# A change to a kernel

A Trainium2 kernel in Tile for eight cores. Each change is traced through the code before it is run; then its result is given, and at the end why.

## The inputs

From the reference program:

~~~python
D_MODEL = 1024
BATCH = 1
SEQ = 1024
DEPTH = 1
HEAD_DIM = 64
FOX_HEADS = 8
NSA_HEADS = 8
NSA_KV_GROUPS = 2
NSA_REP = NSA_HEADS // NSA_KV_GROUPS
CMP_BLOCK = 32
CMP_STRIDE = 16
CMP_HIDDEN = 256
SLC_BLOCK = 64
SLC_TOPK = 16
WINDOW = 512
Q_BLOCK = 128
REL_BUCKETS = 32
REL_MAX_DIST = 128
D_FF = 4 * D_MODEL
RMS_EPS = 1e-6
NEG_INF = -1e30
FORCED_SCORE = 1e4
SCALE = HEAD_DIM ** -0.5
FOX_W = FOX_HEADS * HEAD_DIM
NSA_W = NSA_HEADS * HEAD_DIM
KV_W = NSA_KV_GROUPS * HEAD_DIM
IN_SPLITS = (FOX_W, FOX_W, FOX_W, FOX_HEADS,
             NSA_W, KV_W, KV_W, KV_W, KV_W, KV_W, KV_W, 3 * NSA_HEADS,
             D_MODEL, D_MODEL)
IN_WIDTH = sum(IN_SPLITS)
kernel_name = "hybrid_fox_nsa_gated_block"
_drawn_inputs = setup_float32
def setup_float32(seed: int = 0) -> dict:
    key = jax.random.key(0)
    ks = jax.random.split(key, 20)
    def w(k, shape, fan_in):
        return jax.random.normal(k, shape, jnp.float32) * fan_in ** -0.5
    def gain(k, shape):
        return 1.0 + 0.05 * jax.random.normal(k, shape, jnp.float32)
    nrm = lambda k, shape: jax.random.normal(k, shape, jnp.float32)
    L = DEPTH
    return {
        "x": nrm(ks[0], (BATCH, SEQ, D_MODEL)),
        "rel_bias_table": 0.5 * nrm(ks[1], (REL_BUCKETS, NSA_HEADS)),
        "g_attn": gain(ks[2], (L, D_MODEL)),
        "w_in": w(ks[3], (L, D_MODEL, IN_WIDTH), D_MODEL),
        "b_forget": 3.0 + 0.5 * nrm(ks[4], (L, FOX_HEADS)),
        "cmp_pe_k": 0.5 * nrm(ks[5], (L, CMP_BLOCK, HEAD_DIM)),
        "cmp_w1_k": w(ks[6], (L, CMP_BLOCK * HEAD_DIM, CMP_HIDDEN), CMP_BLOCK * HEAD_DIM),
        "cmp_w2_k": w(ks[7], (L, CMP_HIDDEN, HEAD_DIM), CMP_HIDDEN),
        "cmp_pe_v": 0.5 * nrm(ks[8], (L, CMP_BLOCK, HEAD_DIM)),
        "cmp_w1_v": w(ks[9], (L, CMP_BLOCK * HEAD_DIM, CMP_HIDDEN), CMP_BLOCK * HEAD_DIM),
        "cmp_w2_v": w(ks[10], (L, CMP_HIDDEN, HEAD_DIM), CMP_HIDDEN),
        "w_br_fox": w(ks[11], (L, FOX_W, D_MODEL), FOX_W),
        "w_br_nsa": w(ks[12], (L, NSA_W, D_MODEL), NSA_W),
        "w_out": w(ks[13], (L, D_MODEL, D_MODEL), D_MODEL),
        "g_mlp": gain(ks[14], (L, D_MODEL)),
        "w_ff1": w(ks[15], (L, D_MODEL, D_FF), D_MODEL),
        "w_ff2": w(ks[16], (L, D_FF, D_MODEL), D_FF),
        "g_final": gain(ks[17], (D_MODEL,)),
    }
def setup_float32(seed=0):
    import zlib
    import numpy as np
    out = dict(_drawn_inputs(seed))
    spreads = {}
    factors = {'g_attn': 3.498, 'cmp_pe_k': 7.772}
    for name, (base, spread) in spreads.items():
        noise = np.random.default_rng([zlib.crc32(name.encode()), seed]).standard_normal(out[name].shape)
        drawn = base * np.exp(spread * noise) if base else spread * noise
        out[name] = __import__('jax').numpy.asarray(drawn.astype(out[name].dtype))
    for name, factor in factors.items():
        out[name] = (out[name] * factor).astype(out[name].dtype)
    return out
def setup_inputs():
    return {k: jnp.asarray(v).astype(jnp.bfloat16) for k, v in setup_float32(0).items()}
~~~

## The kernel

This version passes the check below. Parts that the changes do not touch are left out, as marked.

~~~python
import contextlib
import math
import numpy as np
import ml_dtypes
import concourse.bass as bass
from concourse import mybir
from concourse.libnrt import PhysicalAddress, get_dma_mask_from_physical, logical_to_physical_core_id
F32 = mybir.dt.float32
BF = mybir.dt.bfloat16
AF = mybir.ActivationFunctionType
OP = mybir.AluOpType
AX = mybir.AxisListType.X
ALL = ("core_a", "core_b", "hbm")
GROUPS = [list(range(8))]
A2A = "R p S f -> S p R f"
EPS = 1e-6
NEG = -1e30
# ... lines 18 to 32 left out
def _constants():
# ... lines 34 to 42 left out
    ident = np.eye(128, dtype=np.float32)
    flip = ident[::-1].copy()
    causal = np.where(q[None, :] <= q[:, None], 0.0, NEG)
    edge = np.where(q[None, :] > q[:, None], 0.0, NEG)
    pack = np.concatenate([ident, flip, causal, edge], axis=1).astype(bf)
    tri = (q[:, None] <= q[None, :]).astype(np.float32)
    packf = np.concatenate([tri, np.ones((128, 128), np.float32)], axis=1).astype(bf)
    return oh.astype(bf), pack, packf
def kernel(tc, ins, outs):
    nc = tc.nc
    pinned = set()
    class Ordered:
        def __init__(self, engine):
            self.engine = engine
        def __getattr__(self, name):
            f = getattr(self.engine, name)
            def call(*a, **k):
                r = f(*a, **k)
                if self in pinned:
# ... lines 62 to 68 stand in the diff
    packf_d = nc.inline_tensor(packf_np, name="c_packf")
    line_d = nc.dram_tensor("bias_line", [1, NT], BF)
    SYNC = mybir.DependencyInfo(mybir.DependencyClass.Sync, mybir.DependencyReason.DATA)
    gate = [None]
    def load(out, in_):
        d = sp.dma_start(out=out, in_=in_)
        for after in gate[0] or ():
            tc.add_manual_dep(d.ins, after, SYNC, reason="loads behind the exchange")
        return d
    def a2a(out, in_, pattern):
        with tc.collective(replica_groups=GROUPS, shared_outs=[out], sems=1) as cc:
            inc = cc.remote_dma_broadcast_einops(out, in_, remote_sem=cc.sems[0], rearrange=pattern)
            gate[0] = [tc.keep_in_program_order(g.memset(flag[:], 0.0)).ins.name]
            cc.wait_inc(cc.sems[0], inc, acquire=[out])
# ... lines 83 to 86 left out
    def to_partner(out, in_, stream):
        with tc.collective(replica_groups=GROUPS, shared_outs=[out], sems=1, stream=stream) as cc:
# ... lines 89 to 91 left out
            gate[0] = [tc.keep_in_program_order(g.memset(flag[:], 0.0)).ins.name]
            cc.wait_inc(cc.sems[0], 16, acquire=[out])
    def to_first(outs_, ins_):
        k = len(outs_)
        with tc.collective(replica_groups=GROUPS, shared_outs=outs_, sems=k, stream="first") as cc:
# ... lines 97 to 106 left out
    with (
        tc.sbuf_pool(name="w", bufs=6) as wp,
        tc.sbuf_pool(name="c", bufs=1) as cp,
        tc.sbuf_pool(name="a", bufs=3) as ap_,
        tc.psum_pool(name="pS", bufs=2) as pS,
        tc.psum_pool(name="pT", bufs=2) as pT,
        tc.psum_pool(name="pM", bufs=1) as pM,
        tc.psum_pool(name="pF", bufs=1) as pF,
    ):
# ... lines 116 to 122 left out
        ep = es.enter_context(tc.sbuf_pool(name="e", bufs=1))
# ... lines 124 to 128 left out
        s.preload_act_table_set("natural_log_exp_and_others")
        v.memset(tbl[:], 1.0)
        sp.dma_start(out=x[:], in_=ins["x"][0])
        sp.dma_start(out=pack[:], in_=pack_d[:, :])
# ... lines 133 to 135 left out
        ident, flip, causal, edge = (pack[:, i * 128:(i + 1) * 128] for i in range(4))
# ... lines 137 to 142 left out
        sp.dma_start(out=ohx[:], in_=oh_d[:, :])
# ... lines 144 to 150 left out
        packf = ep.tile([128, 256], BF, name="packf")
        g.dma_start(out=packf[:], in_=packf_d[:, :])
# ... lines 153 to 159 left out
        g.dma_start(out=w2[:, 0, :, 0:64], in_=ins["cmp_w2_k"][0].rearrange("(k p) n -> p k n", p=128))
        g.dma_start(out=w2[:, 1, :, 0:64], in_=ins["cmp_w2_v"][0].rearrange("(k p) n -> p k n", p=128))
        flag = cp.tile([1, 1], F32, name="flag")
        eps = cp.tile([128, 1], F32, name="eps")
        v.memset(eps[:], EPS)
        one = cp.tile([128, 1], F32, name="one")
        v.memset(one[:], 1.0)
        send1 = ep.tile([128, 8, S1], BF, name="send1")
        v.memset(send1[64:128, :, 0:128], 0.0)
        v.memset(send1[:, :, 320:392], 1.0)
        send2 = ep.tile([128, 8, S2], BF, name="send2")
        g.memset(send2[:, :, 320:328], 1.0)
        R1z = ep.tile([128, 512], BF, name="R1z")
# ... lines 173 to 193 stand in the diff
        hid = cp.tile([128, 4, 128], BF, name="hid")
        VB = cp.tile([128, 128], BF, name="VB")
        chl = cp.tile([128, 8, 128], BF, name="chl")
        ident2 = cp.tile([128, 128], BF, name="ident2")
        v.tensor_scalar(out=ident2[:], in0=ident, scalar1=2.0, scalar2=None, op0=OP.mult)
        gT = pM.tile([128, 8], BF, name="M")
        pe.transpose(gT[:], gst[:], ident[0:8, 0:8])
        gcol = cp.tile([128, 8], F32, name="gcol")
        v.tensor_copy(out=gcol[:], in_=gT[:])
        lc = pM.tile([128, 16], F32, name="M")
        for j in range(16):
            pe.matmul(lc[:, j:j + 1], ohx[:, j * 128:(j + 1) * 128], tbl[:], start=True, stop=True)
        lcb = ep.tile([128, 16], BF, name="lcb")
        v.tensor_copy(out=lcb[:], in_=lc[:])
        lr = pM.tile([16, 128], BF, name="M")
        pe.transpose(lr[:], lcb[:], ident)
# ... lines 210 to 224 left out
        s.activation(out=rs[:], in_=ssq[:], func=AF.Ln, scale=1.0 / 1024, bias=eps[:])
        s.activation(out=rs[:], in_=rs[:], func=AF.Exp, scale=-0.5)
        dg = ep.tile([128, 2, 128], BF, name="dg")
        v.tensor_scalar(out=dg[:, 0, :], in0=ident, scalar1=rs[:], scalar2=None, op0=OP.mult)
        v.scalar_tensor_tensor(out=dg[:, 1, :], in0=ident, scalar=rs[:], in1=dg[:, 0, :], op0=OP.mult, op1=OP.subtract)
        hT = cp.tile([128, 8, 128], BF, name="hT")
        for h in range(2):
            xT = pT.tile([128, 4, 128], F32, name="T")
# ... lines 233 to 235 left out
            for k in range(0, 4, 2):
                c = slice(4 * h + k, 4 * h + k + 2)
                if h:
                    for j in (k, k + 1):
                        s.activation(out=hT[:, 4 + j, :], in_=xT[:, j, :], func=AF.Copy, scale=gcol[:, 4 + j:5 + j])
                else:
                    v.tensor_tensor(out=hT[:, c, :], in0=xT[:, k:k + 2, :], in1=gcol[:, c].unsqueeze(2).to_broadcast([128, 2, 128]), op=OP.mult)
        za = pS.tile([128, 6, 128], F32, name="S")
        zs = pM.tile([128, 280], F32, name="M")
        for k in range(8):
            for j, c in ((4, 512), (5, 768), (None, None), (0, 0), (1, 128), (2, 256), (3, 384)):
                if j is None:
# ... lines 248 to 252 left out
        def bc4(a):
            return a.unsqueeze(1).to_broadcast([a.shape[0], 4, a.shape[-1]])
        def halves():
            for e in range(2):
                yield e, slice(64 * e, 64 * e + 64), slice(4 * e, 4 * e + 4)
# ... lines 258 to 260 left out
        s.activation(out=send1[0:64, 0::2, 0:128], in_=za[0:64, 0:4, :], func=AF.Copy, scale=0.125)
        for e, hs, ds in halves():
            v.tensor_copy(out=send1[64:128, ds, 128:256], in_=bc4(kk[hs, 0, :]))
            v.tensor_copy(out=send1[0:64, ds, 128:256], in_=bc4(kk[hs, 1, :]))
        s.activation(out=send1[0:64, 1::2, 0:128], in_=za[64:128, 0:4, :], func=AF.Copy, scale=0.125)
        s.copy(out=send1[:, :, 386:389], in_=zs[:, 256:280].rearrange("p (h j) -> p h j", h=8))
        s.copy(out=vv[:], in_=zs[:, 0:256])
        for e, hs, ds in halves():
            g.tensor_copy(out=send1[:, ds, 256:320], in_=bc4(vv[:, 0, 64 * e:64 * e + 64]))
            v.tensor_copy(out=send1[:, ds, 321:385], in_=bc4(vv[:, 1, 64 * e:64 * e + 64]))
        v.tensor_tensor(out=send1[:, :, 389:392], in0=zs[:, 256:280].rearrange("p (h j) -> p h j", h=8), in1=send1[:, :, 386:389], op=OP.subtract)
        a2a(R1[:], send1[:], A2A)
        load(zfv[:, 4:8], win_[:, 4:8, 1024:1544])
        load(zfq, win_[:, :, 0:512])
        load(zkv, win_[:, :, 2056:2312])
        w1 = big(2, 16, 256)
        w1src = [ins[nm][0].rearrange("(h p d) n -> h d p n", h=2, d=64) for nm in ("cmp_w1_k", "cmp_w1_v")]
        for hh in range(2):
            load(w1[64 * hh:64 * hh + 64, 0], w1src[0][hh])
# ... lines 280 to 302 stand in the diff
        def load_ff1(j, h):
            load(wf1[j][:, :, 512 * h:512 * h + 512], f1[:, :, 1024 * j + 512 * h:1024 * j + 512 * h + 512])
# ... lines 305 to 310 stand in the diff
                for k in range(8):
                    pe.matmul(zk[:, j, :], zfk[:, k, 128 * j:128 * j + 128], hT[:, k, :], start=k == 0, stop=k == 7)
            zv = pF.tile([128, 512], F32, name="F")
            for k in range(4):
# ... lines 315 to 321 stand in the diff
                s.copy(out=kT[i][0:64, 1024:1040], in_=peT[64 * i:64 * i + 64, 0:16])
                s.copy(out=kT[i][64:128, 1024:1040], in_=peT[64 * i:64 * i + 64, 16:32])
            yield
            bT = pT.tile([128, 120], BF, name="T")
            pe.transpose(bT[:], BcT[:], ident[0:120, 0:120])
            s.copy(out=Bc[:], in_=bT[:])
            for k in range(4, 8):
                pe.matmul(zv[:], hT[:, k, :], zfv[:, k, 0:512], start=k == 0, stop=k == 7)
            s.copy(out=send2[:, :, 256:320], in_=zv[:].rearrange("p (h d) -> p h d", h=8))
            zf = pT.tile([128, 8], F32, name="T")
            for k in range(8):
                pe.matmul(zf[:], hT[:, k, :], zfv[:, k, 512:520], start=k == 0, stop=k == 7)
            u = ep.tile([128, 8], F32, name="u")
            au = ep.tile([128, 8], F32, name="au")
            v.tensor_tensor(out=u[:], in0=zf[:], in1=bfb[:], op=OP.add)
            v.scalar_tensor_tensor(out=au[:], in0=u[:], scalar=-1.0, in1=u[:], op0=OP.mult, op1=OP.max)
            s.activation(out=au[:], in_=au[:], func=AF.Exp, scale=-1.0)
            s.activation(out=au[:], in_=au[:], func=AF.Ln, bias=one[:])
            v.scalar_tensor_tensor(out=u[:], in0=u[:], scalar=0.0, in1=au[:], op0=OP.min, op1=OP.subtract)
            for m in range(3):
                v.tensor_copy(out=send2[:, :, 321 + m], in_=u[:])
                if m < 2:
                    v.tensor_tensor(out=u[:], in0=u[:], in1=send2[:, :, 321 + m], op=OP.subtract)
            yield
            zq = pF.tile([128, 4, 128], F32, name="F")
            for j in range(4):
                for k in range(8):
                    pe.matmul(zq[:, j, :], zfq[:, k, 128 * j:128 * j + 128], hT[:, k, :], start=k == 0, stop=k == 7)
            for e, hs, ds in halves():
                s.activation(out=send2[0:64, e::2, 0:128], in_=zq[hs, :, :], func=AF.Copy, scale=0.125)
            yield
            zc = pT.tile([128, 512], F32, name="T")
            for j in range(2):
                for k in range(8):
                    pe.matmul(zc[:, 128 * j:128 * j + 128], zkv[:, k, 128 * j:128 * j + 128], hT[:, k, :],
# ... lines 357 to 363 stand in the diff
            a2a(R2[:], send2[:], A2A)
            for hh in range(2):
                load(w1[64 * hh:64 * hh + 64, 1], w1src[1][hh])
            wg = []
            for j in range(2):
                t = big(8, 1024)
                for h in range(2):
                    load(t[:, :, 512 * h:512 * h + 512], win_[:, :, 2848 + 1024 * j + 512 * h:3360 + 1024 * j + 512 * h])
                wg.append(t)
            wbr = big(8, 1024)
            load(wbr[:, 0:4], ins["w_br_fox"][0].rearrange("(k p) n -> p k n", p=128))
            load(wbr[:, 4:8], ins["w_br_nsa"][0].rearrange("(k p) n -> p k n", p=128))
# ... lines 376 to 380 left out
            yield
        wl = []
        zg = z2_gen()
        oacc = cp.tile([128, 8, 64], F32, name="oacc")
        ocmp = cp.tile([128, 8, 64], F32, name="ocmp")
        so = cp.tile([128, 8, 128], BF, name="so")
        def biased(i, win):
            ops = [(i, 1, G[:, 128:256], True)]
            if i:
                ops.append((i - 1, 1, G[:, 0:128], True))
            if win and i >= 4:
                ops.append((i - 4, 1, edge, False))
            return ops
        def scores(S, q, K, b0, nb, extra):
            todo = [(c, min(4, nb - c), q, K(b0 + c, min(4, nb - c))) for c in range(0, nb, 4)]
            todo += [(b - b0, 1, flip if fl else ident, a) for b, _, a, fl in extra]
            todo.sort(key=lambda o: o[0] // 4)
            for n_, (c, n, a, b) in enumerate(todo):
# ... lines 399 to 412 stand in the diff
            for b in range(nb):
                pe.matmul(O, PT[:, b * 128:(b + 1) * 128], V(b0 + b), start=b == 0, stop=b == nb - 1)
# ... lines 415 to 492 stand in the diff
            for i in range(2):
                hs = slice(64 * i, 64 * i + 64)
                g.tensor_copy(out=blk(kT[i][0:64, 0:1024]), in_=R2[hs, :, 128:256])
                g.tensor_copy(out=kT[i][64:128, 0:1008], in_=kT[i][0:64, 16:1024])
            yield
            pe.matmul(cps[:], trif[:, 0:128], lf[:], start=True, stop=False)
            pe.matmul(cps[:], trif[:, 128:256], inc[:], start=False, stop=True)
# ... lines 500 to 509 stand in the diff
                t = pe.transpose(cT[:, r, :], chl[:, r, :], ident)
            v.tensor_copy(out=blk(Kf[64:128, :]), in_=cT[64:128])
            yield
        def compress():
            H = pF.tile([128, 4, 65], F32, name="F")
            for i in range(2):
                if i:
                    yield
                for hf in range(2):
                    for p in range(16):
                        t = pe.matmul(H[:, 2 * i + hf, :], w1[:, i, p, hf * 128:hf * 128 + 128], kT[i][:, p:p + 1025:16],
                                      start=p == 0, stop=p == 15)
            pec = cp.tile([128, 4, 1], F32, name="pec")
            v.tensor_copy(out=pec[:], in_=H[:, :, 64:65])
            hp = cp.tile([128, 4, 63], F32, name="hp")
            v.tensor_tensor(out=hp[:], in0=H[:, :, 0:63], in1=pec[:].to_broadcast([128, 4, 63]), op=OP.add)
            he = cp.tile([128, 4, 63], F32, name="he")
            s.activation(out=he[:], in_=hp[:], func=AF.Tanh, scale=0.5)
            v.scalar_tensor_tensor(out=hid[:, :, 0:63], in0=he[:], scalar=1.0, in1=hp[:], op0=OP.add, op1=OP.mult)
            yield
            ck = pT.tile([128, 128], F32, name="T")
            for hf in range(2):
                t = pe.matmul(ck[:, 0:64], w2[:, 0, hf, :], hid[:, hf, 0:64], start=hf == 0, stop=hf == 1)
            for hf in range(2):
                pe.matmul(ck[:, 64:128], hid[:, 2 + hf, :], w2[:, 1, hf, 0:64], start=hf == 0, stop=hf == 1)
            Kc = cp.tile([128, 64], BF, name="Kc")
            g.memset(Kc[64:128, :], 0.0)
            for a, b in ((Kc[0:64, :], 0), (VB[0:64, 0:64], 64), (VB[64:128, 64:128], 64)):
                v.tensor_scalar(out=a, in0=ck[0:64, b:b + 64], scalar1=0.5, scalar2=None, op0=OP.mult)
            yield
            S = pS.tile([128, 8, 64], F32, name="S")
            for i in range(8):
                t = pe.matmul(S[:, i, :], R1[:, i, 0:128], Kc[:], start=i == 0, stop=False)
                pe.matmul(S[:, i, :], flip, Bc[:, 56 - 8 * i:120 - 8 * i], start=False, stop=i == 7)
            m8 = cp.tile([128, 8, 1], F32, name="m8")
            v.tensor_reduce(out=m8[:], in_=S[:], axis=AX, op=OP.max)
            v.tensor_scalar(out=m8[:], in0=m8[:], scalar1=-1e29, scalar2=None, op0=OP.max)
            pc = cp.tile([128, 8, 64], F32, name="pc")
            v.tensor_tensor(out=pc[:], in0=S[:], in1=m8[:].to_broadcast([128, 8, 64]), op=OP.subtract)
            pcb = cp.tile([128, 8, 64], BF, name="pcb")
            s.activation(out=pcb[:], in_=pc[:], func=AF.Exp)
            s8 = cp.tile([128, 8, 1], F32, name="s8")
            v.tensor_reduce(out=s8[:], in_=pcb[:], axis=AX, op=OP.add)
            v.tensor_scalar(out=s8[:], in0=s8[:], scalar1=1e-30, scalar2=None, op0=OP.max)
            v.reciprocal(out=s8[:], in_=s8[:])
            v.tensor_tensor(out=s8[:], in0=s8[:], in1=rx[:, :, 0:1], op=OP.mult)
            yield
            T = pT.tile([128, 4, 128], BF, name="T")
# ... lines 558 to 564 stand in the diff
            for b in range(4):
                t = pe.matmul(O[:, 2 * b:2 * b + 2, :].rearrange("p a b -> p (a b)"), PT[:, b * 128:(b + 1) * 128], VB[:], start=b == 0, stop=b == 3)
            v.tensor_tensor(out=ocmp[:], in0=O[:], in1=s8[:].to_broadcast([128, 8, 64]), op=OP.mult)
            g.tensor_tensor(out=so[:, :, 64:128], in0=oacc[:], in1=ocmp[:], op=OP.add)
            yield
        th = cp.tile([128, 16, 128], F32, name="th")
        def gates():
            for j in range(4):
                t = pF.tile([128, 4, 128], F32, name="F")
                w = wl[0][0][j // 2]
                for m in range(4):
                    c = ((j % 2) * 4 + m) * 128
                    for k in range(8):
                        pe.matmul(t[:, m, :], w[:, k, c:c + 128], hT[:, k, :], start=k == 0, stop=k == 7)
                    if m < 3:
# ... lines 580 to 623 stand in the diff
        for n in range(2):
            pe.matmul(X[n][:], ident2[:], x[:, 512 * n:512 * n + 512], start=True, stop=False)
        pinned.clear()
        wg, wbr, wo = wl[0]
        es.close()
        lp = es.enter_context(tc.sbuf_pool(name="l", bufs=1, reuse_waits="tile"))
        gfin = lp.tile([128, 1024], BF, name="gfin")
        g.dma_start(out=gfin[:], in_=ins["g_final"][:].partition_broadcast(128))
        gmlp = lp.tile([128, 1024], BF, name="gmlp")
        g.dma_start(out=gmlp[:], in_=ins["g_mlp"][0, :].partition_broadcast(128))
        R3 = lp.tile([128, 2, 8, 64], BF, name="R3")
        a2a(R3[:], so[:].rearrange("p s (a f) -> p s a f", a=2), "R p S a f -> S p a R f")
# ... lines 636 to 642 left out
        for a in range(2):
            oTp = (pF if a else pM).tile([128, 4, 128], BF, name="F" if a else "M")
            for b in range(4):
                pe.transpose(oTp[:, b, :], R3[:, a, 2 * b:2 * b + 2, :].rearrange("p h f -> p (h f)"), ident)
            (s.copy if a else v.tensor_copy)(out=oT[:, 4 * a:4 * a + 4, :], in_=oTp[:])
        mT = lp.tile([128, 8, 128], BF, name="mT")
        for hf in range(2):
            t = pS.tile([128, 8, 128], F32, name="S")
# ... lines 651 to 655 left out
            fs = slice(4 * hf, 4 * hf + 4)
            m1 = lp.tile([128, 4, 128], F32, name="rl", bufs=2)
            m2 = lp.tile([128, 4, 128], F32, name="rl", bufs=2)
            v.scalar_tensor_tensor(out=m1[:], in0=th[:, fs, :], scalar=1.0, in1=t[:, 0:4, :], op0=OP.add, op1=OP.mult)
            v.scalar_tensor_tensor(out=m2[:], in0=th[:, 8 + 4 * hf:12 + 4 * hf, :], scalar=1.0, in1=t[:, 4:8, :], op0=OP.add, op1=OP.mult)
            v.tensor_tensor(out=mT[:, fs, :], in0=m1[:], in1=m2[:], op=OP.add)
# ... lines 662 to 668 left out
        f0 = pS.tile([128, 4, 128], F32, name="S")
        pinned.add(pe)
        for n in range(2):
            x2T = (pF if n else pM).tile([128, 4, 128], BF, name="F" if n else "M")
            for q in range(2):
                c = slice(512 * n + 256 * q, 512 * n + 256 * q + 256)
                v.scalar_tensor_tensor(out=x2b[:, c], in0=X[n][:, 256 * q:256 * q + 256], scalar=0.5, in1=gmlp[:, c], op0=OP.mult, op1=OP.mult)
                for k in (2 * q, 2 * q + 1):
                    pe.transpose(x2T[:, k, :], x2b[:, 512 * n + k * 128:512 * n + k * 128 + 128], ident)
                s.copy(out=h2[:, 4 * n + 2 * q:4 * n + 2 * q + 2, :], in_=x2T[:, 2 * q:2 * q + 2, :])
# ... lines 679 to 681 left out
        pinned.clear()
        for n in range(2):
            s.activation(out=x2[:, 512 * n:512 * n + 512], in_=X[n][:], func=AF.Copy, scale=0.5)
        junk3 = hT[:].rearrange("p a b -> p (a b)")
        hp = lp.tile([128, 8, 128], BF, name="hp")
        to_partner(hp[:], h2[:], "rows")
# ... lines 688 to 694 left out
        v.tensor_scalar(out=r2[:], in0=ss2[:], scalar1=1.0 / 1024, scalar2=EPS, op0=OP.mult, op1=OP.add)
        v.reciprocal(out=r2[:], in_=r2[:])
        act = lp.tile([128, 2, 16, 128], BF, name="act")
        for i, h in enumerate((h2, hp)):
            for fg in range(4):
                t = f0 if i + fg == 0 else pT.tile([128, 4, 128], F32, name="T")
# ... lines 701 to 705 left out
                rl = lp.tile([128, 4, 128], F32, name="rl", bufs=2)
                s.activation(out=rl[:], in_=t[:], func=AF.Relu)
                if i == 1 and fg == 3:
                    tc.keep_in_program_order(s.preload_act_table_set("natural_log_exp_and_others"))
                v.tensor_tensor(out=act[:, i, 4 * fg:4 * fg + 4, :], in0=rl[:], in1=rl[:], op=OP.mult)
        def second(i):
            Y = pS.tile([128, 1024], F32, name="S")
# ... lines 713 to 720 left out
        s.copy(out=ys[:, 512:1024], in_=Y[:, 512:1024])
# ... lines 722 to 730 left out
        v.scalar_tensor_tensor(out=x2[:], in0=yr[:], scalar=r2[:], in1=x2[:], op0=OP.mult, op1=OP.add)
        Y = pS.tile([128, 1024], F32, name="S")
        Y2 = pS.tile([128, 1024], F32, name="S")
        for n, (a, b) in enumerate(parts):
# ... lines 735 to 737 left out
            v.scalar_tensor_tensor(out=x2[:, a:b], in0=y, scalar=r2[:], in1=x2[:, a:b], op0=OP.mult, op1=OP.add)
            s.activation(out=junk3[:, a:b], in_=x2[:, a:b], func=AF.Square, accum_out=ss3[:, n:n + 1])
            v.tensor_tensor(out=xg[:, a:b], in0=x2[:, a:b], in1=gfin[:, a:b], op=OP.mult)
            if n == 1:
                v.tensor_tensor(out=rf[:], in0=ss3[:, 0:1], in1=ss3[:, 1:2], op=OP.add)
                v.tensor_scalar(out=rf[:], in0=rf[:], scalar1=1.0 / 1024, scalar2=EPS, op0=OP.mult, op1=OP.add)
        s.activation(out=rf[:], in_=ss3[:, 2:3], func=AF.Ln, scale=1.0 / 1024, bias=rf[:])
        s.activation(out=rf[:], in_=rf[:], func=AF.Exp, scale=-0.5)
        o = [oT[:, 2 * n:2 * n + 2, :].rearrange("p a b -> p (a b)") for n in range(4)]
        for n in range(4):
            c = slice(256 * n, 256 * n + 256)
            if n % 2:
                s.activation(out=o[n], in_=xg[:, c], func=AF.Copy, scale=rf[:])
            else:
                v.tensor_scalar(out=o[n], in0=xg[:, c], scalar1=rf[:], scalar2=None, op0=OP.mult)
        to_first(every, o)
        out_ = outs[0][0].rearrange("(r p) f -> p r f", p=128)
        sp.dma_start(out=out_[:, 0, :], in_=oT[:].rearrange("p a b -> p (a b)"))
        for n in range(4):
            (s if n % 2 else sp).dma_start(out=out_[:, 1:8, 256 * n:256 * n + 256], in_=every[n])
        es.close()
~~~

## The check

Each version is built for the chip and then run in the instruction-level simulator with its race detector on. The run must end, and the outputs must be finite and agree with the reference within bounds. A version can fail by a data race, a semaphore race, a deadlock, NaN or inf, wrong values, a read of memory that it has not written, or a refusal by the build. The simulator fills memory that was never written with NaN and refuses most reads of bytes that still belong to an earlier tile. Tile gives a tile its slot at its first write; tiles of one tag take their slots in the order in which the code first writes them, while other ready work may be reordered; a deadlock over slots is found when the kernel is built. The race detector takes semaphore waits and drains, with what follows from them, as order. Queue order serves between TensorE's matmuls and transposes, except in the row-tile case below; on another engine it does not order a compute instruction's write after an earlier compute instruction's read, whatever the distance. It also counts as data races, when nothing orders them, two engines on one PSUM bank and 32-partition quadrant, reads included; two matmuls from different row tiles of one tiling mode into one bank and quadrant; and two Pool instructions in which different Q7 cores both read or both write the same 16 partitions, the cores being counted from each operand's start partition. A wait on an engine's compute instruction covers its earlier compute instructions. Most reads of SBUF or PSUM bytes last written under another tensor's name are refused, padding included.

## Change 1, to the kernel above

~~~diff
--- before.py
+++ after.py
@@ -62,7 +62,7 @@
                     tc.keep_in_program_order(r)
                 return r
             return call
-    v, s, g, pe, sp = Ordered(nc.vector), nc.scalar, nc.gpsimd, Ordered(nc.tensor), nc.sync
+    v, s, g, pe, sp = Ordered(nc.vector), Ordered(nc.scalar), nc.gpsimd, Ordered(nc.tensor), nc.sync
     oh_np, pack_np, packf_np = _constants()
     oh_d = nc.inline_tensor(oh_np, name="c_onehot")
     pack_d = nc.inline_tensor(pack_np, name="c_pack")
@@ -173,21 +173,14 @@
         v.memset(R1z[:], 0.0)
         R1 = cp.tile([128, 8, S1], BF, name="R1")
         R2 = cp.tile([128, 8, S2], BF, name="R2")
-        Qn = cp.tile([128, 1024], BF, name="Qn")
         Qf = cp.tile([128, 1024], BF, name="Qf")
         Kf = cp.tile([128, 1024], BF, name="Kf")
         Ks = cp.tile([128, 1024], BF, name="Ks")
-        Kw = cp.tile([128, 1024], BF, name="Kw")
         ones8 = cp.tile([128, 8], F32, name="ones8")
         v.memset(ones8[:], 1.0)
-        mm = cp.tile([128, 8, 128], BF, name="mm")
         v.memset(Ks[64:128, :], 0.0)
-        g.memset(Ks[64:65, :], 1.0)
-        v.memset(Kw[64:128, :], 0.0)
-        g.memset(Kw[96:97, :], 1.0)
         g.memset(Qf[64:128, :], 0.0)
         g.memset(Qf[64:96, :], 1.0)
-        v.memset(mm[:], 0.0)
         kT = [cp.tile([128, 1040], BF, name=f"kT{i}") for i in range(2)]
         for t in kT:
             g.memset(t[64:128, 1008:1024], 0.0)
@@ -280,23 +273,12 @@
         warm = pF.tile([128, 512], F32, name="F")
         for _ in range(11):
             pe.matmul(warm[:], R1z[:, 0:128], R1z[:], start=True, stop=True)
-        pinned.add(pe)
+        pinned.update((pe, v, s))
         g.memset(hid[:], 0.0)
         g.memset(VB[:], 0.0)
         g.memset(chl[:], 0.0)
-        g.memset(chl[:, :, 96], 1.0)
         def blk(t):
             return t.rearrange("p (r c) -> p r c", r=8)
-        for h in (slice(0, 4), slice(4, 8)):
-            c = slice(128 * h.start, 128 * h.stop)
-            v.tensor_copy(out=Ks[0:64, c].rearrange("p (r c) -> p r c", r=4), in_=R1[64:128, h, 128:256])
-            v.tensor_copy(out=Kw[0:64, c].rearrange("p (r c) -> p r c", r=4), in_=R1[0:64, h, 128:256])
-            v.tensor_copy(out=Qn[0:64, c].rearrange("p (r c) -> p r c", r=4), in_=R1[0:64, h, 0:128])
-        rx = cp.tile([128, 8, 3], F32, name="rx")
-        v.tensor_tensor(out=rx[:], in0=R1[:, :, 386:389], in1=R1[:, :, 389:392], op=OP.add)
-        s.activation(out=rx[:], in_=rx[:], func=AF.Exp, scale=-1.0)
-        v.tensor_scalar(out=rx[:], in0=rx[:], scalar1=1.0, scalar2=None, op0=OP.add)
-        v.reciprocal(out=rx[:], in_=rx[:])
         wf1, wf2 = [], []
         f1 = ins["w_ff1"][0].rearrange("(k p) n -> p k n", p=128)
         f2 = ins["w_ff2"][0].rearrange("(k p) n -> p k n", p=128)
@@ -305,6 +287,15 @@
         def load_ff2(j, h):
             load(wf2[j][:, 4 * h:4 * h + 4], f2[:, 8 * j + 4 * h:8 * j + 4 * h + 4, :])
         trif = cp.tile([128, 256], F32, name="trif")
+        rx = cp.tile([128, 8, 3], F32, name="rx")
+        def unpack1():
+            for h in (slice(0, 4), slice(4, 8)):
+                c = slice(128 * h.start, 128 * h.stop)
+                v.tensor_copy(out=Ks[0:64, c].rearrange("p (r c) -> p r c", r=4), in_=R1[64:128, h, 128:256])
+            v.tensor_tensor(out=rx[:], in0=R1[:, :, 386:389], in1=R1[:, :, 389:392], op=OP.add)
+            s.activation(out=rx[:], in_=rx[:], func=AF.Exp, scale=-1.0)
+            v.tensor_scalar(out=rx[:], in0=rx[:], scalar1=1.0, scalar2=None, op0=OP.add)
+            v.reciprocal(out=rx[:], in_=rx[:])
         def z2_gen():
             zk = pT.tile([128, 4, 128], F32, name="T")
             for j in range(4):
@@ -315,7 +306,7 @@
                 pe.matmul(zv[:], hT[:, k, :], zfv[:, k, 0:512], start=k == 0, stop=k == 7)
             for e, hs, ds in halves():
                 s.copy(out=send2[64:128, e::2, 0:128], in_=zk[hs, :, :])
-            tc.keep_in_program_order(s.copy(out=trif[:], in_=packf[:]))
+            s.copy(out=trif[:], in_=packf[:])
             peT = pT.tile([128, 32], BF, name="T")
             pe.transpose(peT[:], pes[:], ident[0:32, 0:32])
             for i in range(2):
@@ -357,7 +348,7 @@
                               start=k == 0, stop=k == 7)
             cc_ = ep.tile([128, 2, 128], BF, name="cc_")
             s.copy(out=cc_[:], in_=zc[:, 0:256])
-            tc.keep_in_program_order(s.preload_act_table_set("exp_and_others"))
+            s.preload_act_table_set("exp_and_others")
             for e, hs, ds in halves():
                 g.tensor_copy(out=send2[0:64, ds, 128:256], in_=bc4(cc_[hs, 0, :]))
                 v.tensor_copy(out=send2[64:128, ds, 128:256], in_=bc4(cc_[hs, 1, :]))
@@ -399,14 +390,6 @@
                 first = n_ == 0 or todo[n_ - 1][0] // 4 != c // 4
                 last = n_ == len(todo) - 1 or todo[n_ + 1][0] // 4 != c // 4
                 pe.matmul(S[:, c * 128:(c + n) * 128], a, b, start=first, stop=last)
-        def scoresT(S, q, K, b0, nb, extra):
-            todo = [(b, K(b0 + b, 1), q) for b in range(nb)]
-            todo += [(b - b0, a, flip if fl else ident) for b, _, a, fl in extra]
-            todo.sort(key=lambda o: o[0])
-            for n_, (c, a, b) in enumerate(todo):
-                first = n_ == 0 or todo[n_ - 1][0] // 4 != c // 4
-                last = n_ == len(todo) - 1 or todo[n_ + 1][0] // 4 != c // 4
-                pe.matmul(S[:, c * 128:(c + 1) * 128], a, b, start=first, stop=last)
         def cols(t):
             return lambda b, n: t[:, b * 128:(b + n) * 128]
         def pv(O, PT, V, b0, nb):
@@ -415,78 +398,72 @@
         vs = lambda b: R1[:, b, 256:321]
         vw = lambda b: R1[:, b, 321:386]
         kw1 = lambda b, n: R1[:, b:b + n, 128:256]
-        def weights(q, K, b0, nb, extra):
-            PT = ap_.tile([128, 1024], BF, name="PT", bufs=4)
-            for c in range(0, nb, 4):
-                n = min(4, nb - c)
-                T = pT.tile([128, 512], F32, name="T")
-                scoresT(T[:], q, K, b0 + c, n, [e for e in extra if 0 <= e[0] - b0 - c < n])
-                s.activation(out=PT[:, c * 128:(c + n) * 128], in_=T[:, 0:n * 128], func=AF.Exp)
-                yield
-            return PT
-        def nsa(i):
-            q1 = R1[:, i, 0:128]
-            q2 = Qn[:, i * 128:(i + 1) * 128]
-            n0, b1 = i + 1, max(0, i - 4)
-            n1 = i + 1 - b1
-            if i < 4:
-                S = pS.tile([128, 1024], F32, name="S")
-                scores(S[:, 0:512], q1, cols(Ks), 0, n0, biased(i, False))
-                scores(S[:, 512:1024], q1, kw1, b1, n1, biased(i, True))
-                v.tensor_reduce(out=mm[:, i, 0:64:32], in_=S[:].rearrange("p (a n) -> p a n", a=2)[:, :, 0:n0 * 128], axis=AX, op=OP.max, negate=True)
-            else:
-                for a, (K, b, n) in enumerate(((cols(Ks), 0, n0), (kw1, b1, n1))):
-                    S = pS.tile([128, 1024], F32, name="S")
-                    scores(S[:], q1, K, b, n, biased(i, a == 1))
-                    v.tensor_reduce(out=mm[:, i, 32 * a:32 * a + 1], in_=S[:, 0:n * 128], axis=AX, op=OP.max, negate=True)
-                    if a == 0:
-                        yield
-            yield
-            t = (pF if 3 < i < 7 else pT).tile([128, 128], BF, name="F" if 3 < i < 7 else "T")
-            pe.transpose(t[:], mm[:, i, :], ident)
-            s.copy(out=Qn[64:128, i * 128:(i + 1) * 128], in_=t[0:64, :])
-            yield
-            P0 = yield from weights(q2, cols(Ks), 0, n0, biased(i, False))
-            P1 = yield from weights(q2, cols(Kw), b1, n1, biased(i, True))
+        def turned(w, n, on):
+            T = pT.tile([128, 1024], BF, name="T")
+            for b in range(n):
+                pe.transpose(T[:, b * 128:(b + 1) * 128], w[:, b * 128:(b + 1) * 128], ident)
+            WT = ap_.tile([128, 1024], BF, name="WT", bufs=4)
+            (s.copy if on is s else on.tensor_copy)(out=WT[:, 0:n * 128], in_=T[:, 0:n * 128])
+            return WT
+        half = {}
+        def combine(i, O):
+            ri = ap_.tile([128, 2, 1], F32, name="ri")
+            v.reciprocal(out=ri[:], in_=O[:, :, 64:65])
+            v.tensor_tensor(out=ri[:, :, 0], in0=ri[:, :, 0], in1=rx[:, i, 1:3], op=OP.mult)
+            Ob = ap_.tile([128, 2, 64], F32, name="Ob")
+            v.tensor_tensor(out=Ob[:], in0=O[:, :, 0:64], in1=ri[:].to_broadcast([128, 2, 64]), op=OP.mult)
+            g.tensor_tensor(out=oacc[:, i, :], in0=Ob[:, 0, :], in1=Ob[:, 1, :], op=OP.add)
+        def small(i, on):
+            q1, n = R1[:, i, 0:128], i + 1
+            nm = ap_.tile([128, 2], F32, name="nm", bufs=4)
+            S = pS.tile([128, 2, 512], F32, name="S")
+            scores(S[:, 1, :], q1, kw1, 0, n, biased(i, True))
+            scores(S[:, 0, :], q1, cols(Ks), 0, n, biased(i, False))
+            v.tensor_reduce(out=nm[:], in_=S[:, :, 0:n * 128], axis=AX, op=OP.max, negate=True)
+            yield
+            W = ap_.tile([128, 1024], BF, name="W", bufs=4)
+            for a in range(2):
+                s.activation(out=W[:, a * n * 128:(a + 1) * n * 128], in_=S[:, a, 0:n * 128], func=AF.Exp, bias=nm[:, a:a + 1])
+            yield
+            WT = turned(W[:], 2 * n, on)
+            yield
             O = pM.tile([128, 2, 65], F32, name="M")
-            pv(O[:, 0, :], P0[:], vs, 0, n0)
-            pv(O[:, 1, :], P1[:], vw, b1, n1)
-            Ob = ap_.tile([128, 2, 65], F32, name="Ob")
-            s.copy(out=Ob[:], in_=O[:])
-            ri = ap_.tile([128, 2], F32, name="ri")
-            O = Ob
-            v.reciprocal(out=ri[:], in_=O[:, :, 64])
-            v.tensor_tensor(out=ri[:], in0=ri[:], in1=rx[:, i, 1:3], op=OP.mult)
-            v.tensor_scalar(out=oacc[:, i, :], in0=O[:, 0, 0:64], scalar1=ri[:, 0:1], scalar2=None, op0=OP.mult)
-            v.scalar_tensor_tensor(out=oacc[:, i, :], in0=O[:, 1, 0:64], scalar=ri[:, 1:2], in1=oacc[:, i, :], op0=OP.mult, op1=OP.add)
-        def fox(i):
-            q = Qf[:, i * 128:(i + 1) * 128]
-            n = i + 1
+            pv(O[:, 0, :], WT[:], vs, 0, n)
+            pv(O[:, 1, :], WT[:, n * 128:], vw, 0, n)
+            combine(i, O)
+        def large(i, kind, on):
+            b0 = max(0, i - 4) if kind == 1 else 0
+            n = i + 1 - b0
+            q = Qf[:, i * 128:(i + 1) * 128] if kind == 2 else R1[:, i, 0:128]
+            nm = ap_.tile([128, 1], F32, name="nm1", bufs=4)
             S = pS.tile([128, 1024], F32, name="S")
-            scores(S[:], q, cols(Kf), 0, n, [(i, 1, causal, False)])
-            v.tensor_reduce(out=mm[:, i, 96:97], in_=S[:, 0:n * 128], axis=AX, op=OP.max, negate=True)
-            yield
-            t = pT.tile([128, 128], BF, name="T")
-            pe.transpose(t[:], mm[:, i, :], ident)
-            s.copy(out=Qf[96:128, i * 128:(i + 1) * 128], in_=t[96:128, :])
-            yield
-            PT = yield from weights(q, cols(Kf), 0, n, [(i, 1, causal, False)])
-            O = pM.tile([128, 65], F32, name="M")
-            pv(O[:], PT[:], lambda b: R2[:, b, 256:321], 0, n)
-            Ob = ap_.tile([128, 65], F32, name="Ob1")
-            s.copy(out=Ob[:], in_=O[:])
-            ri = ap_.tile([128, 1], F32, name="ri1")
-            O = Ob
-            v.reciprocal(out=ri[:], in_=O[:, 64:65])
-            v.tensor_scalar(out=so[:, i, 0:64], in0=O[:, 0:64], scalar1=ri[:], scalar2=None, op0=OP.mult)
+            scores(S[:], q, (cols(Ks), kw1, cols(Kf))[kind], b0, n, [(i, 1, causal, False)] if kind == 2 else biased(i, kind == 1))
+            v.tensor_reduce(out=nm[:], in_=S[:, 0:n * 128], axis=AX, op=OP.max, negate=True)
+            yield
+            W = ap_.tile([128, 1024], BF, name="W", bufs=4)
+            s.activation(out=W[:, 0:n * 128], in_=S[:, 0:n * 128], func=AF.Exp, bias=nm[:])
+            yield
+            WT = turned(W[:], n, on)
+            half[i, kind] = WT
+            yield
+            if kind == 1:
+                O = pM.tile([128, 2, 65], F32, name="M")
+                pv(O[:, 0, :], half[i, 0][:], vs, 0, i + 1)
+                pv(O[:, 1, :], WT[:], vw, b0, n)
+                combine(i, O)
+            elif kind == 2:
+                O = pM.tile([128, 65], F32, name="M")
+                pv(O[:], WT[:], lambda b: R2[:, b, 256:321], 0, n)
+                ri = ap_.tile([128, 1], F32, name="ri1")
+                v.reciprocal(out=ri[:], in_=O[:, 64:65])
+                s.activation(out=so[:, i, 0:64], in_=O[:, 0:64], func=AF.Copy, scale=ri[:])
         def unpack2():
             lf = cp.tile([128, 8], F32, name="lf")
-            pinned.add(v)
-            v.tensor_tensor(out=lf[:], in0=R2[:, :, 322], in1=R2[:, :, 323], op=OP.add)
-            v.tensor_tensor(out=lf[:], in0=lf[:], in1=R2[:, :, 321], op=OP.add)
+            g.tensor_tensor(out=lf[:], in0=R2[:, :, 322], in1=R2[:, :, 323], op=OP.add)
+            g.tensor_tensor(out=lf[:], in0=lf[:], in1=R2[:, :, 321], op=OP.add)
             inc = cp.tile([128, 8], F32, name="inc")
             v.tensor_tensor_scan(out=inc[:], data0=ones8[:], data1=lf[:], initial=0.0, op0=OP.mult, op1=OP.add)
-            v.tensor_tensor(out=inc[:], in0=inc[:], in1=lf[:], op=OP.subtract)
+            g.tensor_tensor(out=inc[:], in0=inc[:], in1=lf[:], op=OP.subtract)
             cps = pF.tile([128, 8], F32, name="F")
             g.tensor_copy(out=blk(Qf[0:64, :]), in_=R2[0:64, :, 0:128])
             g.tensor_copy(out=blk(Kf[0:64, :]), in_=R2[64:128, :, 0:128])
@@ -500,10 +477,9 @@
             cn = cp.tile([128, 8], F32, name="cn")
             v.tensor_scalar(out=cn[:], in0=cps[:], scalar1=-1.0, scalar2=None, op0=OP.mult)
             for m in range(3):
-                v.tensor_copy(out=chl[:, :, 64 + m], in_=cn[:])
+                g.tensor_copy(out=chl[:, :, 64 + m], in_=cn[:])
                 if m < 2:
-                    v.tensor_tensor(out=cn[:], in0=cn[:], in1=chl[:, :, 64 + m], op=OP.subtract)
-            pinned.remove(v)
+                    g.tensor_tensor(out=cn[:], in0=cn[:], in1=chl[:, :, 64 + m], op=OP.subtract)
             yield
             cT = pT.tile([128, 8, 128], BF, name="T")
             for r in range(8):
@@ -558,7 +534,7 @@
             pf = pcb[:].rearrange("p a b -> p (a b)")
             for b in range(4):
                 t = pe.transpose(T[:, b, :], pf[:, b * 128:(b + 1) * 128], ident)
-            PT = ap_.tile([128, 1024], BF, name="PT", bufs=4)
+            PT = ap_.tile([128, 1024], BF, name="WT", bufs=4)
             v.tensor_copy(out=PT[:, 0:512], in_=T[:].rearrange("p a b -> p (a b)"))
             yield
             O = pT.tile([128, 8, 64], F32, name="T")
@@ -580,44 +556,28 @@
                         yield
                 s.activation(out=th[:, 4 * j:4 * j + 4, :], in_=t[:], func=AF.Tanh, scale=0.5)
                 yield
-        units = [nsa(i) for i in range(8)] + [fox(i) for i in range(8)]
         cg, gg, ug = compress(), gates(), unpack2()
         def go(*steps):
             for u_ in steps:
-                next(units[u_] if isinstance(u_, int) else u_, None)
-        def turn(n, between, after):
-            i = n % 8
-            between = list(between)
-            for c in range(i // 4 + 1 if n >= 8 else 2 if i < 4 else i // 4 + 3):
-                go(n)
-                if c and between:
-                    go(between.pop(0))
-            go(*between)
-            if n < 15:
-                go(n + 1)
-            go(*after)
-            go(n)
+                next(u_, None)
+        units = [small(i, v) for i in range(4)]
+        for i in range(4, 8):
+            units += [large(i, 0, v), large(i, 1, s)]
+        units += [large(i, 2, s if i % 2 else v) for i in range(8)]
+        fill = {1: [zg], 3: [zg], 5: [zg], 7: [ug], 8: [ug], 9: [cg], 10: [ug], 11: [cg], 12: [cg], 13: [cg, gg], 14: [gg, gg], 15: [cg, gg, gg],
+                16: [gg, gg], 17: [cg, gg], 18: [gg, gg], 19: [cg, gg]}
         go(zg)
+        unpack1()
         busy = pT.tile([128, 512], F32, name="T")
         for _ in range(3):
             pe.matmul(busy[:], R1z[:, 0:128], R1z[:], start=True, stop=True)
-        go(0, 1, 0)
-        turn(0, [2], [])
-        turn(1, [3], [zg])
-        turn(2, [zg], [zg, 4])
-        turn(3, [4, 5], [5])
-        turn(4, [6], [ug, 6])
-        turn(5, [ug, 7], [7])
-        turn(6, [cg, ug], [cg])
-        turn(7, [8, 9], [cg])
-        turn(8, [10], [gg])
-        turn(9, [cg, 11], [gg])
-        turn(10, [12], [gg])
-        turn(11, [cg, 13], [gg])
-        turn(12, [14], [gg])
-        turn(13, [cg, 15], [gg])
-        turn(14, [gg], [gg])
-        turn(15, [cg, gg], [])
+        go(units[0], units[1], units[0], units[1])
+        for n, u_ in enumerate(units):
+            go(u_)
+            go(*units[n + 2:n + 3])
+            go(*fill.get(n, ()))
+            go(u_)
+            go(*units[n + 2:n + 3])
         for _ in gg:
             pass
         X = (pT.tile([128, 512], F32, name="T"), pT.tile([128, 512], F32, name="T"))
~~~

### Trace

1. The diff, in order.
 - `s` becomes `Ordered(nc.scalar)`.
 - `Qn`, `Kw`, `mm` and their memsets go, as do the ones in `Ks[64:65]`.
 - `pinned` now holds pe, v and s. The ones in `chl[:, :, 96]` go. The R1 unpacking moves into `unpack1()`, without the Kw and Qn copies.
 - Two explicit `keep_in_program_order` calls go, and so does `scoresT`.
 - `weights`/`nsa`/`fox` give way to `turned`/`small`/`large`/`combine`, with tags W, WT, nm, nm1 (bufs 4), ri, Ob, ri1, and PSUM tags S, T, M.
 - In `unpack2` several small operations move from v to g, and the local pinning of v goes.
 - `compress` takes tag WT for its `PT`.
 - The `turn` schedule gives way to a 20-unit loop with a `fill` table.

2. Does the wrapper break any ScalarE call? `__getattr__` forwards `copy`, `activation`, `dma_start` and `preload_act_table_set`. While `s` is pinned, the result goes to `tc.keep_in_program_order(r)`, which the old code also applied to `s.copy(...)` and to the preload. `on is s` compares the wrapper with itself, so `s.copy` is chosen as meant. Closed by `return r` in `call`.

3. PSUM space. `S` is [128, 1024] F32 = 4096 bytes = 2 banks, times 2 = 4. In `turned`, `T` is [128, 1024] BF = 2048 bytes = 1 bank, times 2 = 2. M and F take 1 each, for 8 in all. `small(3)` turns 2n = 8 blocks, 1024 columns, which just fits. A bf16 transpose writes unit-step runs of 128, an even count, which the Trainium skill's PSUM page allows.

4. SBUF space. Qn, Kw and mm free 3 x 2 KiB and PT frees 4 x 2 KiB. W and WT add 8 x 2 KiB. For these tiles the growth is 2 KiB. Several pool tiles stand in omitted lines, so no total can be formed.

5. Operands of the new instructions. In `combine`, `v.tensor_tensor(out=Ob[:], in0=O[:, :, 0:64], in1=ri...)` has one PSUM input. `g.tensor_tensor(out=oacc...)` reads `Ob` in SBUF only. In `unpack2`, the g operations read R2, lf, inc, cn and chl, all SBUF; `cps` in PSUM is still read by v. The exp takes `bias=nm[:, a:a + 1]`, a [128, 1] operand in F32. GpSimd never meets PSUM here.

6. Does dropping the max rows change the algebra? The maximum now enters as the exp bias, so `Qn[64:128]` is not needed. `R1[64:128, i, 0:128]` comes from `v.memset(send1[64:128, :, 0:128], 0.0)`, so `kw1`'s upper rows contribute 0, as do those of `Ks`. For FoX, `Qf[64:96]` is 1 and `Qf[96:128]` is 0, so Kf rows 64 to 66 add the cumulative terms. The formula holds if Kf rows 64:128 carry data.

7. Slots along the pinned order. `go(units[0], units[1], units[0], units[1])` writes S0 and S1, then exps both. Trip n=0: u0 turns, u2 writes its S, u0 finishes on M, u2 exps. At any trip unit n+1 has already exped, so at most unit n+2's S is live when a fill runs. `compress` then takes the second S and frees it within one segment. T is copied out inside `turned`. In WT, `half[i, 0]` lives until the next unit's last stage: at most two live of 4. `zv` holds F from zg's first segment to its second (n=1). `cps` uses F at n=8, H from n=9 to n=11, and gates from n=13. No cycle is found.

8. Index the units, since readers of R2, Qf and Kf must follow their writers. small gives 0..3. i=4 gives 4 and 5, i=5 gives 6 and 7, i=6 gives 8 and 9, i=7 gives 10 and 11. `large(i, 2, ...)` gives 12..19, so unit 12 is FoX block 0.

9. zg's segments: the first before `unpack1()`, then n=1, 3 and 5, the last doing `a2a(R2...)` and filling `wl`. The code between the start and that point has four yields, so n=5 reaches the exchange, ahead of ug at n=7. `wl[0]` in gates is read from n=13 on. That order stands.

10. ug's segments. A, up to the yield after the kT copies, writes `Qf[0:64]` and `Kf[0:64]`. B, up to the next yield, writes `chl[:, :, 64 + m]`. C builds `cT` and does `v.tensor_copy(out=blk(Kf[64:128, :]), in_=cT[64:128])`. The table has `7: [ug], 8: [ug]` and `10: [ug]`, so A, B and C run at n=7, 8 and 10.

11. Where does unit 12 first read Kf? The loop runs `go(u_)`, `go(*units[n + 2:n + 3])`, `go(*fill.get(n, ()))`. At n=10 that is: unit 10 turns; unit 12 runs stage 1; then ug runs C. Unit 12's stage 1 is `scores(S[:], q, (..., cols(Kf))[kind], ...)`, a matmul over `Kf[:, 0:128]`, all 128 partitions. It is traced ahead of C's write to `Kf[64:128, :]`.

12. Does another line write Kf rows 64:128 earlier? The setup hunk memsets Ks and Qf and only allocates Kf: `Kf = cp.tile([128, 1024], BF, name="Kf")`. Segment A writes rows 0:64 only. Omitted lines that run before that allocation cannot name Kf, and the lines between it and the loop that could hold such a write are printed or in the diff, apart from short gaps showing no sign of one.

13. Could the scheduler put C's copy first? Dependencies follow trace order: a read traced first yields a write-after-read edge, so C's copy waits for the matmul. PE is pinned as well. The matmul therefore reads unwritten bytes on every schedule, and no race is involved, since that edge orders the pair. In the old schedule ug's third step came in `turn(6, ...)`, before fox unit 8 was first stepped in `turn(7, [8, 9], ...)`.

14. Consequence: Kf sits in pool `c` with bufs=1, in bytes holding the simulator's NaN fill. Units 13 to 19 start at n=11 or later, after C, and read complete data. The remaining gg and cg calls show no unwritten source.

15. Weighing: steps 2 to 7 and 9 give no failure. Steps 11 to 13 give one certain on every schedule: FoX block 0's score matmul takes `Kf[64:128, 0:128]` before its only write. The NaN it would spread is a consequence; the first event is the read of never-written memory. The forecast is a failure there.

Verdict before the run: it reads memory that it has not written, or goes out of bounds (chance of passing: 4 in 100).

### Result

The version read memory that it had not written, or went out of bounds.

~~~text
concourse.bass_interp.WorkerFailure: Worker process crashed during simulation: 1 (exit code 1), 2 (exit code 1), 3 (exit code 1), 5 (exit code 1), 6 (exit code 1), 7 (exit code 1), 8 (exit code 1)
Worker 1 raised RuntimeError: Attempt to read data for sbuf tensor Kf_169 (id: 27) accessed memory that's partially uninitialized
(The other workers' errors are in this exception's `raised`, and on stderr.)
~~~

## Trying a fix

Steps 10 to 12 found this. The message's partially uninitialized `Kf_169` is `Kf`: rows 0:64 are filled, rows 64:128 are not. A repair must trace `unpack2`'s third segment before trip n=10, so `fill` is the place.

~~~diff
--- before.py
+++ after.py
@@ -565,5 +565,5 @@
             units += [large(i, 0, v), large(i, 1, s)]
         units += [large(i, 2, s if i % 2 else v) for i in range(8)]
-        fill = {1: [zg], 3: [zg], 5: [zg], 7: [ug], 8: [ug], 9: [cg], 10: [ug], 11: [cg], 12: [cg], 13: [cg, gg], 14: [gg, gg], 15: [cg, gg, gg],
+        fill = {1: [zg], 3: [zg], 5: [zg], 7: [ug], 8: [ug], 9: [ug], 10: [cg], 11: [cg], 12: [cg], 13: [cg, gg], 14: [gg, gg], 15: [cg, gg, gg],
                 16: [gg, gg], 17: [cg, gg], 18: [gg, gg], 19: [cg, gg]}
         go(zg)
~~~

`ug` now runs at n=7, 8 and 9, so the copy into `Kf[64:128]` precedes unit 12's scores at n=10. `compress` starts at n=10, after `cps`, and still frees F at n=11, before `gates` at n=13. `cT` takes one T slot and releases it in its segment. Every generator keeps its number of steps. What remains is a race or wrong values that the first stop hid, perhaps in left-out lines or the new Pool operations. Chance of passing: 84 in 100.

The patched version passed the check.

The pass confirms that the read was the trace-order fault. The patch cures it: the third `ug` segment now writes `Kf[64:128]` before unit 12 starts, so unit 12's score matmul now depends on that copy instead of the copy waiting for the matmul. It gives up no part of the change; the first `compress` segment moves from n=9 to n=10, one trip later. The patched version was not run on a chip. The try says that a repair must trace the segment before trip n=10, in `fill`; that is too strict. It need only be traced before unit 12's first step, which a changed order of the calls inside trip n=10 would also give.

## Why change 1 failed

The deciding rule comes from the code and the message: a read traced before the only printed write sees what the bytes held, and the simulator refuses a score matmul's read of bytes that were never written. Before the change, the order of the `turn` calls protected these lines.

By the code a chip would be harmed: the matmul multiplies those stale rows by `Qf[64:128]`, whose rows 64 to 95 hold ones, and corrupts block 0's scores.

The trace in hindsight. Step 11 decided it, with steps 8 and 10 supplying unit 12 and the segments at n=7, 8 and 10; these recount correctly.

Step 9 is false where it says "The code between the start and that point has four yields": three printed yields precede `a2a(R2[:], send2[:], A2A)`, and the fourth follows it. The first `go(zg)` and n=1, 3 and 5 run four segments, so n=5 does reach the exchange.

Step 12 rested on left-out lines ("short gaps showing no sign of one"); the message settles that part of `Kf` was unwritten. Step 4 gave no space total; the simulator ran, so the build did not refuse. Step 7 found no cycle over slots, and the patched version, which shifts `compress` by one trip at its start, passed as well.

To carry over. When generator stages are rescheduled, find the trip and position in the trip of each buffer's first reader, look-ahead steps included, and check that the segment writing every partition it reads is traced earlier.
